# Reordered input projections for earlier attention, with query readiness tracked per row tile

A Trainium2 kernel in Tile, reviewed for correctness before it was run.

## The reference

~~~python
import jax, jax.numpy as jnp
from jax import lax
import numpy as np
D_MODEL = 1024
BATCH = 1
SEQ = 1024
DEPTH = 2
N_HEADS = 16
N_KV_HEADS = 2
HEAD_DIM = 64
GROUP = N_HEADS // N_KV_HEADS
ROT_DIM = HEAD_DIM // 4
ROPE_THETA = 500000.0
WINDOW = 128
BLOCK = 128
CONV_CH = D_MODEL // 2
CONV_WIDTH = 31
D_FF = -(-(8 * D_MODEL) // (3 * 256)) * 256
EPS = 1e-6
Q_W = N_HEADS * HEAD_DIM
KV_W = N_KV_HEADS * HEAD_DIM
IN_W = Q_W + 2 * KV_W + 2 * CONV_CH + 2 * D_MODEL
SPLITS = tuple(int(s) for s in np.cumsum([Q_W, KV_W, KV_W, CONV_CH, CONV_CH, D_MODEL])[:])
kernel_name = "hybrid_swa_sink_conformer_gated"
def rmsnorm(x, g):
    xf = x.astype(jnp.float32)
    y = xf * lax.rsqrt(jnp.mean(xf * xf, axis=-1, keepdims=True) + EPS)
    return (y * g.astype(jnp.float32)).astype(x.dtype)
def layernorm(x, g, b):
    xf = x.astype(jnp.float32)
    mu = jnp.mean(xf, axis=-1, keepdims=True)
    var = jnp.mean(jnp.square(xf - mu), axis=-1, keepdims=True)
    y = (xf - mu) * lax.rsqrt(var + EPS)
    return (y * g.astype(jnp.float32) + b.astype(jnp.float32)).astype(x.dtype)
def rope_tables(seq):
    inv_freq = ROPE_THETA ** (-jnp.arange(0, ROT_DIM, 2, dtype=jnp.float32) / ROT_DIM)
    ang = jnp.arange(seq, dtype=jnp.float32)[:, None] * inv_freq[None, :]
    return jnp.cos(ang), jnp.sin(ang)
def partial_rope(x, cos, sin):
    half = ROT_DIM // 2
    c = cos[None, :, None, :].astype(x.dtype)
    s = sin[None, :, None, :].astype(x.dtype)
    x1, x2, xp = x[..., :half], x[..., half:ROT_DIM], x[..., ROT_DIM:]
    return jnp.concatenate([x1 * c - x2 * s, x2 * c + x1 * s, xp], axis=-1)
def sliding_window_attention(q, k, v, sinks):
    B, T = q.shape[0], q.shape[1]
    nb = T // BLOCK
    qb = q.reshape(B, nb, BLOCK, N_KV_HEADS, GROUP, HEAD_DIM)
    def band(t):
        tp = jnp.pad(t, ((0, 0), (BLOCK, 0), (0, 0), (0, 0)))
        tp = tp.reshape(B, nb + 1, BLOCK, N_KV_HEADS, HEAD_DIM)
        return jnp.concatenate([tp[:, :-1], tp[:, 1:]], axis=2)
    kb, vb = band(k), band(v)
    scale = HEAD_DIM ** -0.5
    s = jnp.einsum('bnqkgd,bnskd->bnkgqs', qb, kb,
                   preferred_element_type=jnp.float32) * scale
    qi = jnp.arange(BLOCK)[:, None]
    sj = jnp.arange(2 * BLOCK)[None, :]
    rel = qi + BLOCK - sj
    kpos = jnp.arange(nb)[:, None, None] * BLOCK - BLOCK + sj
    mask = (rel >= 0) & (rel < WINDOW) & (kpos >= 0)
    s = jnp.where(mask[None, :, None, None], s, -jnp.inf)
    sink = sinks.astype(jnp.float32).reshape(N_KV_HEADS, GROUP)[None, None, :, :, None, None]
    m = jnp.maximum(jnp.max(s, axis=-1, keepdims=True), sink)
    p = jnp.exp(s - m)
    p = p / (jnp.sum(p, axis=-1, keepdims=True) + jnp.exp(sink - m))
    o = jnp.einsum('bnkgqs,bnskd->bnqkgd', p.astype(v.dtype), vb)
    return o.reshape(B, T, N_HEADS * HEAD_DIM)
def conformer_conv(u, ug, w_dw, b_dw, ln_g, ln_b, w_pw):
    a = u * jax.nn.sigmoid(ug)
    y = lax.conv_general_dilated(
        a, w_dw[:, None, :].astype(a.dtype), window_strides=(1,),
        padding=[(CONV_WIDTH - 1, 0)],
        dimension_numbers=('NWC', 'WIO', 'NWC'),
        feature_group_count=CONV_CH) + b_dw.astype(a.dtype)
    y = layernorm(y, ln_g, ln_b)
    y = jax.nn.silu(y)
    return jnp.einsum('btc,cd->btd', y, w_pw)
def setup_inputs(seed: int = 0) -> dict:
    key = jax.random.key(seed)
    ks = jax.random.split(key, 16)
    f32 = jnp.float32
    def nrm(k, shape, scale):
        return jax.random.normal(k, shape, f32) * scale
    return {
        "x": nrm(ks[0], (BATCH, SEQ, D_MODEL), 1.0),
        "norm_mix": 1.0 + nrm(ks[1], (DEPTH, D_MODEL), 0.02),
        "w_in": nrm(ks[2], (DEPTH, D_MODEL, IN_W), D_MODEL ** -0.5),
        "q_norm": 1.0 + nrm(ks[3], (DEPTH, HEAD_DIM), 0.02),
        "k_norm": 1.0 + nrm(ks[4], (DEPTH, HEAD_DIM), 0.02),
        "sinks": nrm(ks[5], (DEPTH, N_HEADS), 0.5),
        "conv_w": nrm(ks[6], (DEPTH, CONV_WIDTH, CONV_CH), CONV_WIDTH ** -0.5),
        "conv_b": nrm(ks[7], (DEPTH, CONV_CH), 0.02),
        "conv_ln_g": 1.0 + nrm(ks[8], (DEPTH, CONV_CH), 0.02),
        "conv_ln_b": nrm(ks[9], (DEPTH, CONV_CH), 0.02),
        "w_conv_out": nrm(ks[10], (DEPTH, CONV_CH, D_MODEL), CONV_CH ** -0.5),
        "w_out": nrm(ks[11], (DEPTH, D_MODEL, D_MODEL), D_MODEL ** -0.5),
        "norm_ffn": 1.0 + nrm(ks[12], (DEPTH, D_MODEL), 0.02),
        "w_gate_up": nrm(ks[13], (DEPTH, D_MODEL, 2 * D_FF), D_MODEL ** -0.5),
        "w_down": nrm(ks[14], (DEPTH, D_FF, D_MODEL), D_FF ** -0.5),
    }
def reference(x, norm_mix, w_in, q_norm, k_norm, sinks, conv_w, conv_b, conv_ln_g,
              conv_ln_b, w_conv_out, w_out, norm_ffn, w_gate_up, w_down):
    B, T = x.shape[0], x.shape[1]
    cos, sin = rope_tables(T)
    for l in range(DEPTH):
        h = rmsnorm(x, norm_mix[l])
        proj = jnp.einsum('btd,de->bte', h, w_in[l])
        q, k, v, u, ug, ga, gb = jnp.split(proj, SPLITS, axis=-1)
        q = q.reshape(B, T, N_HEADS, HEAD_DIM)
        k = k.reshape(B, T, N_KV_HEADS, HEAD_DIM)
        v = v.reshape(B, T, N_KV_HEADS, HEAD_DIM)
        q = partial_rope(rmsnorm(q, q_norm[l]), cos, sin)
        k = partial_rope(rmsnorm(k, k_norm[l]), cos, sin)
        a_out = sliding_window_attention(q, k, v, sinks[l])
        c_out = conformer_conv(u, ug, conv_w[l], conv_b[l], conv_ln_g[l],
                               conv_ln_b[l], w_conv_out[l])
        merged = jax.nn.sigmoid(ga) * a_out + jax.nn.sigmoid(gb) * c_out
        x = x + jnp.einsum('btd,de->bte', merged, w_out[l])
        h2 = rmsnorm(x, norm_ffn[l])
        gu = jnp.einsum('btd,df->btf', h2, w_gate_up[l])
        g, up = jnp.split(gu, 2, axis=-1)
        x = x + jnp.einsum('btf,fd->btd', jax.nn.silu(g) * up, w_down[l])
    return x
_drawn_inputs = setup_inputs
def setup_inputs(seed=0):
    import zlib
    import numpy as np
    out = dict(_drawn_inputs(seed))
    spreads = {}
    factors = {'norm_mix': 4.544,
     'q_norm': 8.0,
     'k_norm': 8.0,
     'sinks': 28.707,
     'conv_b': 3.132,
     'conv_ln_g': 5.149,
     'conv_ln_b': 5.727,
     'norm_ffn': 2.893}
    for name, (base, spread) in spreads.items():
        noise = np.random.default_rng([zlib.crc32(name.encode()), seed]).standard_normal(out[name].shape)
        drawn = base * np.exp(spread * noise) if base else spread * noise
        out[name] = __import__('jax').numpy.asarray(drawn.astype(out[name].dtype))
    for name, factor in factors.items():
        out[name] = (out[name] * factor).astype(out[name].dtype)
    return out
~~~

## The kernel before

This version passed the check below.

Parts that the change does not touch are left out, as marked.

~~~python
import heapq
import itertools
from contextlib import ExitStack
import numpy as np
import concourse.bass as bass
import concourse.tile as tile
from concourse import mybir
from concourse.masks import make_identity
from concourse._compat import with_exitstack
F32 = mybir.dt.float32
F32R = mybir.dt.float32r
U32 = mybir.dt.uint32
AF = mybir.ActivationFunctionType
ALU = mybir.AluOpType
AX = mybir.AxisListType
PSUM = bass.MemoryType.PSUM
DRAM = bass.MemoryType.DRAM
P = 128
T = 1024
D = 1024
DEPTH = 2
KD = D // P
NB = T // P
HD = 64
NH = 16
CC = 4
CW = 31
DFF = 2816
NF = DFF // P
EPS = 1e-6
NEG = -1.0e30
HALF = 512
V_GM = 0
V_GF = 8
V_GQ = 16
V_GK = 20
V_CB = 21
V_LG = 25
V_LB = 29
V_CWT = 33
V_SK = V_CWT + CC * CW
V_IN = V_SK + NH
NV = V_IN + 4 * 8
W_Q, W_K, W_V, W_U, W_UG, W_GA, W_GB = 0, 8, 9, 10, 14, 18, 26
@with_exitstack
def trunk(ctx, tc, xT, win, wcv, wout, wgu, wdn, vecs, cosT, sinT, cosQ, sinQ, outT):
    nc = tc.nc
    def pool(name, bufs=1, space=None, stack=None, side=None):
        kw = dict(name=name, bufs=bufs, reuse_waits="tile")
        if side is not None:
            kw["side"] = side
        if space is not None:
            kw["space"] = space
        if space is DRAM:
            kw.pop("reuse_waits")
        return (stack or ctx).enter_context(tc.tile_pool(**kw))
# ... lines 57 to 62 left out
    ident = cst.tile([P, P], F32, name="ident")
    make_identity(nc, ident)
    onesD = cst.tile([P, 1], F32, name="onesD")
    nc.gpsimd.memset(onesD, 1.0 / D)
    onesC = cst.tile([P, 1], F32, name="onesC")
    nc.gpsimd.memset(onesC, 1.0 / HALF)
    onesmat = cst.tile([P, P], F32, name="onesmat")
    nc.gpsimd.memset(onesmat, 1.0)
    meanmat = cst.tile([P, P], F32, name="meanmat")
    nc.gpsimd.memset(meanmat, 1.0 / HALF)
    blk1 = cst.tile([P, 2], F32, name="blk1")
# ... lines 74 to 76 left out
    mprev = cst.tile([P, P], F32, name="mprev")
# ... lines 78 to 80 left out
    mneg = cst.tile([P, P], F32, name="mneg")
# ... lines 82 to 84 left out
    mhalf = cst.tile([P, 16], F32, name="mhalf")
    nc.gpsimd.memset(mhalf, -0.5)
    vec = []
    for l in range(DEPTH):
        v = cst.tile([P, NV], F32, name=f"vec{l}")
# ... lines 90 to 94 left out
    for l in range(DEPTH):
        for j in INPROJ:
            wseq.append((win[l, j], KD * P))
        for i in range(8):
# ... lines 99 to 104 left out
    def fetch(limit=len(wseq)):
        limit = min(limit, wends[part[0]])
        while given[2] < limit and given[2] <= given[0] + AHEAD + 1:
            src, n = wseq[given[2]]
            raw = wp.tile([P, n], F32, tag="raw", bufs=WRAW, name="raw")
# ... lines 110 to 112 left out
        while given[1] < given[2] and given[1] <= given[0] + AHEAD:
            n = wseq[given[1]][1]
            raw = raws.pop(0)
            wh = wp.tile([P, n], F32R, tag="wh", bufs=WHI, name="wh")
            wl = wp.tile([P, n], F32R, tag="wl", bufs=WLO, name="wl")
# ... lines 118 to 127 left out
    def piece(src, n=HALF, eng=None):
        hi = fw.tile([P, n], F32R, tag="phi", bufs=NPC, name="phi")
        nc.scalar.copy(hi, src)
        lo = fw.tile([P, n], F32R, tag="plo", bufs=NPC, name="plo")
        (eng or nc.gpsimd).tensor_tensor(out=lo, in0=src, in1=hi.bitcast(F32), op=ALU.subtract)
        return hi, lo
    def wraw(src, n=KD * P):
        r = fw.tile([P, n], F32, tag="fraw", bufs=NRAW, name="fraw")
        nc.sync.dma_start(r, src)
        return r
    def fsum():
        return fw.tile([P, HALF], F32, tag="fs", bufs=4, name="fs")
    def stream(l):
        c0, c1 = slice(0, HALF), slice(HALF, 2 * HALF)
        sub = lambda o, a, b, op=ALU.subtract: nc.vector.tensor_tensor(out=o, in0=a, in1=b, op=op)
        for i, f in enumerate(FORD):
            g, u = wraw(wgu[l, f]), wraw(wgu[l, NF + f])
            if i < NCL:
# ... lines 146 to 163 left out
        for _, (a, ac), (b, bc) in DOWN:
            for p in range(NG):
                r = fw.tile([P, D], F32, tag="fraw", bufs=NRAW, name="fraw")
# ... lines 167 to 184 left out
    def after(n, fn):
        at(clock[0] + n, fn)
    busy = set()
    turn = [0]
    def when_free(bank, n, fn):
# ... lines 190 to 195 left out
    def tick():
        clock[0] += 1
        while events and events[0][0] <= clock[0]:
            heapq.heappop(events)[2]()
    def flush():
        while events:
            heapq.heappop(events)[2]()
    def mm3(ps, w, wc, x, first, last, ns=(0, 1)):
        wh, wl = w
        xh, xl = x
        for j, (a, b) in enumerate(((wh, xh), (wh, xl), (wl, xh))):
            for n in ns:
                sl = slice(n * HALF, (n + 1) * HALF)
                nc.tensor.matmul(ps[:, sl], a[:, wc], b[:, sl],
                                 start=first and j == 0, stop=last and j == 2)
    def pstile(wide=False):
        turn[0] = (turn[0] + 1) % 3 if wide else 0
        if wide and turn[0] == 2:
            return psm.tile([P, 4, 2 * P], F32, tag="S", bufs=1, name="ps").rearrange("p a b -> p (a b)")
        return psm.tile([P, T], F32, tag="ps", bufs=2, name="ps")
    def ps_pT(name):
        return psm.tile([P, HALF], F32, tag="pT", bufs=1, name=name)
    def ps_o(name):
        return psm.tile([P, HALF], F32, tag="po", bufs=1, name=name)
# ... lines 220 to 228 left out
    def t4(name):
        return tp.tile([P, T], F32, tag="t4", bufs=T4, name=name)
    def pair(tag_i):
        h = hlp.tile([P, T], F32R, tag="hl", bufs=16, name=f"h{tag_i}")
        l_ = hlp.tile([P, T], F32R, tag="hl", bufs=16, name=f"l{tag_i}")
# ... lines 234 to 257 left out
    def rsqrt_eps(pss, out):
        tmp = sm.tile([P, NB], F32, tag="rse", name="rse")
# ... lines 260 to 273 left out
    for l in range(DEPTH):
# ... lines 275 to 280 left out
        if l == 0:
# ... lines 282 to 288 left out
            xin = [ip.tile([P, T], F32, name=f"xi{e}") for e in range(KD)]
# ... lines 290 to 303 left out
        e64 = mp.tile([P, NB], F32, name="e64")
        R = mp.tile([P, T], F32, name="R")
        lsum = mp.tile([P, T], F32, name="lsum")
        yd = [dp.tile([P, T], F32, name=f"yd{l}_{c}") for c in range(CC)]
        zd = [dp.tile([P, T], F32, name=f"zd{l}_{c}") for c in range(CC)]
        mA = [dp.tile([P, T], F32, name=f"mA{l}_{i}") for i in range(8)]
        sB = [dp.tile([P, T], F32, name=f"sB{l}_{i}") for i in range(8)]
        qr = [dp.tile([2, 2, 8, 8, T], F32, name=f"qr{l}_{g}") for g in range(2)]
        qn = [dp.tile([2, 3 * P, T], F32, name=f"qn{l}_{g}") for g in range(2)]
        att = ExitStack()
        ap_ = pool("ap", 1, None, att)
        def norm_a():
            rtok = sm.tile([P, NB], F32, tag="rtok", name="rtok")
# ... lines 317 to 322 left out
        def tables(cos, sin):
            ts = [ap_.tile([P, T], F32, tag="A", bufs=AB, name=n) for n in ("ct", "st_")]
# ... lines 325 to 344 left out
        kh = [ap_.tile([P, T], F32R, name=f"kh{h}") for h in range(2)]
        kl = [ap_.tile([P, T], F32R, name=f"kl{h}") for h in range(2)]
        vv = ap_.tile([P, NB, 2, P], F32R, name="vv")
        def keys(ps):
# ... lines 349 to 356 left out
            f8 = sm.tile([P, 16], F32, tag="f8", name="f8")
            def norm():
                fk = sm.tile([P, 16], F32, tag="fk", name="fk")
                ssb = sm.tile([P, NB, 2], F32, tag="ssb", name="ssb")
# ... lines 361 to 412 left out
        def conv_g(c, ps):
# ... lines 414 to 416 left out
            a = ap_.tile([P, T + CW - 1], F32, tag="a", bufs=2, name="a")
# ... lines 418 to 420 left out
        def conv_taps():
            for c in range(CC):
                while c not in avals:
                    yield 0
                a = avals.pop(c)
                w0 = V_CWT + c * CW
                y = ap_.tile([P, T], F32, tag="y", bufs=YB, name="y")
# ... lines 428 to 433 left out
                    if j == CW - 1:
                        if c == 0:
                            nc.scalar.copy(lsum, y)
                        else:
                            nc.gpsimd.tensor_tensor(out=lsum, in0=lsum, in1=y, op=ALU.add)
                        nc.sync.dma_start(yd[c], y)
                    yield 1
            while True:
                yield 0
        taps = conv_taps()
        conv_done = [0]
        def tap(when):
            if next(taps):
                conv_done[0] += 1
                when += TS
            else:
                when += 0.5
            if conv_done[0] < CC * CW:
                at(when, lambda: tap(when))
            else:
                when_free('pT', LN1, ln_mean)
        def ln_mean():
            ys = {}
            def load(c):
                ys[c] = ap_.tile([P, T], F32, tag="a", bufs=2, name="y")
                nc.sync.dma_start(ys[c], yd[c])
            def mean(n):
                sl = slice(n * HALF, (n + 1) * HALF)
                pb = ps_pT("pmu")
                nc.tensor.matmul(pb, meanmat, lsum[:, sl], start=True, stop=True)
                nc.scalar.copy(lsum[:, sl], pb)
            def center(c):
                y = ys[c]
                nc.vector.tensor_tensor(out=y, in0=y, in1=lsum, op=ALU.subtract)
                sq = s2 if c == 0 else t4("sq")
                nc.scalar.activation(sq, y, AF.Square)
                nc.sync.dma_start(yd[c], y)
                if c > 0:
                    after(2, lambda: nc.vector.tensor_tensor(out=s2, in0=s2, in1=sq, op=ALU.add))
                if c < 2:
                    load(c + 2)
            def var():
                rln = sm.tile([P, NB], F32, tag="rln", name="rln")
                rsqrt_eps(tokmean(ps_o("pssl"), s2, onesC), rln)
                load(0)
                load(1)
                def spread():
                    dg = diag(rln)
                    for n in range(2):
                        when_free('pT', 1.5 + 2 * n, lambda n=n: bcast_half(ps_pT("pb"), dg, lsum, n))
                after(4, spread)
                for c in range(CC):
                    after(10 + LC[c], lambda c=c: out(c))
            def out(c):
                y = ys[c]
                nc.vector.tensor_tensor(out=y, in0=y, in1=lsum, op=ALU.mult)
                nc.scalar.activation(y, y, AF.Silu, bias=V(V_LB + c), scale=V(V_LG + c))
                nc.sync.dma_start(zd[c], y)
                if c < 2:
                    load(c + 2)
            s2 = ap_.tile([P, T], F32, tag="y", bufs=YB, name="s2")
            load(0)
            load(1)
            mean(0)
            when_free('pT', 2, lambda: mean(1))
            for c in range(CC):
                after(4 + LC[c], lambda c=c: center(c))
            when_free('po', 4 + LC[3] + 6, var)
        qready = {}
        ssq = {}
        qtab = []
        units_done = [0]
        def queries(t, ps):
            g, m = t // 4, t % 4
            gain = V(V_GQ + m)
            if t == 0:
                qtab.extend(tables(cosQ, sinQ))
            sq = t4("sqh")
            def store(*x):
                for w in range(2):
                    dst = qn[g][w, (m - 1) * P:m * P] if m else qr[g][w].rearrange("s h r t -> (s h r) t")
                    nc.sync.dma_start(dst, x[w])
            if m:
                hi, lo = (ap_.tile([P, T], F32R, tag=f"q{w}", bufs=1, name=f"q{w}") for w in "hl")
                nc.scalar.activation(hi, ps, AF.Copy, scale=gain)
                nc.scalar.activation(sq, ps, AF.Square)
                def rest():
                    nc.vector.scalar_tensor_tensor(out=lo, in0=ps, scalar=gain, in1=hi.bitcast(F32),
                                                   op0=ALU.mult, op1=ALU.subtract)
                    store(hi.bitcast(F32), lo.bitcast(F32))
                after(QL, rest)
            else:
                q32 = t4("q32")
                nc.scalar.activation(q32, ps, AF.Copy, scale=gain)
                nc.scalar.activation(sq, ps, AF.Square)
                rot = rope(q32, [(0, HD, HD), (HD, 0, HD)], qtab)
                def split():
                    rope_add(q32, rot)
                    hi = t4("q0h")
                    nc.scalar.copy(hi.bitcast(F32R), q32)
                    after(1.5, lambda: low(hi))
                def low(hi):
                    nc.vector.tensor_tensor(out=q32.bitcast(F32R), in0=q32, in1=hi, op=ALU.subtract)
                    store(hi, q32)
                after(QSP, split)
            def norm():
                pss = headnorm(sq, V(V_IN + 8 * m, 8), 8)
                if m == 0:
                    ssq[g] = sm.tile([P, NB, 8], F32, tag="ssq", bufs=2, name="ssq")
                    base = e64.unsqueeze(2).broadcast_to([P, NB, 8])
                else:
                    base = ssq[g]
                busy.add('po')
                def add():
                    nc.vector.tensor_tensor(out=ssq[g], in0=pss, in1=base, op=ALU.add)
                    busy.remove('po')
                    for i in ((), (0,), (1,), (2, 3))[m]:
                        factors(g, i)
                after(QN2, add)
            when_free('po', QN, norm)
        def factors(g, p):
            i = 4 * g + p
            if units_done[0] < 4 * (i - 1):
                after(1, lambda: factors(g, p))
                return
            fq = sm.tile([P, 16], F32, tag="fq", bufs=3, name="fq")
            nfq = sm.tile([P, 16], F32, tag="nfq", bufs=3, name="nfq")
            sr = sm.tile([P, NB, 2], F32, tag="sr", bufs=3, name="sr")
            own = ssq[g][:, :, 2 * p:2 * p + 2]
            fv = fq.rearrange("p (b h) -> p b h", h=2)
            nc.gpsimd.tensor_tensor(out=fv, in0=own, in1=mhalf.rearrange("p (b h) -> p b h", h=2), op=ALU.pow)
            qs = [ap_.tile([P, T], F32R, tag="qs", bufs=QSB, name=f"qs{h}") for h in range(2)]
            for h in range(2):
                hh = 2 * p + h
                for w in range(2):
                    q = qs[h].bitcast(F32)
                    nc.sync.dma_start(q[w * HD:w * HD + 16], qr[g][w, :, hh])
                    nc.sync.dma_start(q[w * HD + 16:(w + 1) * HD], qn[g][w, hh * 48:(hh + 1) * 48])
            def finish():
                nc.vector.tensor_scalar(out=nfq, in0=fq, scalar1=-1.0, scalar2=None, op0=ALU.mult)
                nc.vector.tensor_tensor(out=sr, in0=own, in1=fv, op=ALU.mult)
                nc.vector.tensor_tensor(
                    out=sr, in0=sr,
                    in1=V(V_SK + 2 * i, 2).unsqueeze(1).broadcast_to([P, NB, 2]), op=ALU.mult)
            after(4, finish)
            at(clock[0] + 5, lambda: qready.update({i: (fq, nfq, sr, qs)}))
        def units():
            n = units_done[0]
            if n // 4 not in qready:
                after(0.5, units)
                return
            unit_s(n // 4, n % 4)
            units_done[0] += 1
            if n < 31:
                after(SP, units)
        Av = {}
        def unit_s(i, j):
            fq, nfq, sr, qs = qready[i]
            hk = i // 4
            if j == 0:
                Av[i] = ap_.tile([P, T], F32, tag="A", bufs=AB, name="A")
            S = psm.tile([P, 4, 2 * P], F32, tag="S", bufs=1, name="S")
            for n in range(4):
                b, h = 2 * j + n // 2, n % 2
                qb = qs[h][:, b * P:(b + 1) * P]
                c0 = P if b == 0 else 0
                ks = slice(b * P - P + c0, (b + 1) * P)
                nc.tensor.matmul(S[:, n, c0:], qb, kh[hk][:, ks], start=True, stop=False)
                nc.tensor.matmul(S[:, n, c0:], qb, kl[hk][:, ks], start=False, stop=True)
            sc = ap_.tile([P, 4, P + 1], F32, tag="sc", bufs=SCB, name="sc")
            nc.gpsimd.tensor_copy(sc[:, :, P], sr[:, 2 * j:2 * j + 2].rearrange("p b h -> p (b h)"))
            f0 = 2 if j == 0 else 0
            nc.scalar.copy(sc[:, f0:, 0:P], S[:, f0:, P:])
            den = sm.tile([P, 4], F32, tag="den", bufs=3, name="den")
            def top():
                if j == 0:
                    nc.vector.tensor_tensor(out=sc[:, 0:2, 0:P], in0=S[:, 0:2, P:],
                                            in1=mneg.unsqueeze(1).broadcast_to([P, 2, P]), op=ALU.add)
                nc.vector.copy_predicated(
                    sc[:, f0:, 0:P], mprev.bitcast(U32).unsqueeze(1).broadcast_to([P, 4 - f0, P]),
                    S[:, f0:, 0:P])
                mx = sm.tile([P, 4], F32, tag="mx", name="mx")
                nc.vector.tensor_reduce(out=mx, in_=sc, axis=AX.X, op=ALU.max)
                nm = sm.tile([P, 4], F32, tag="nm", name="nm")
                nc.vector.tensor_tensor(out=nm, in0=mx, in1=nfq[:, 4 * j:4 * j + 4], op=ALU.mult)
                for n in range(4):
                    nc.scalar.activation(sc[:, n], sc[:, n], AF.Exp, bias=nm[:, n:n + 1],
                                         scale=fq[:, 4 * j + n:4 * j + n + 1], accum_out=den[:, n:n + 1])
            def norm():
                ri = sm.tile([P, 4], F32, tag="ri", name="ri")
# ... lines 624 to 629 left out
        def unit_t(i, j, sc):
# ... lines 631 to 634 left out
            ph = ap_.tile([P, 4, P], F32R, tag="ph", bufs=1, name="ph")
            nc.scalar.copy(ph, pt)
            pl = ap_.tile([P, 4, P], F32R, tag="pl", bufs=1, name="pl")
            after(0.6, lambda: masks(i, j, pt, ph, pl))
        def masks(i, j, pt, ph, pl):
# ... lines 640 to 642 left out
            for k, src in enumerate((ph, pl)):
                mo = ap_.tile([P, 4, P], F32R, tag=f"mo{k}", bufs=1, name="mo")
# ... lines 645 to 650 left out
        def unit_o(i, j, own, prv):
            hk = i // 4
            A = Av[i]
            busy.add('po')
            po = ps_o("po")
            for bi in range(2):
                b = 2 * j + bi
                terms = [(b, own[0]), (b, own[1])]
                if b > 0:
                    terms += [(b - 1, prv[0]), (b - 1, prv[1])]
                for n, (kb, pm) in enumerate(terms):
                    nc.tensor.matmul(po[:, bi * 2 * P:(bi + 1) * 2 * P], vv[:, kb, hk, :],
                                     pm[:, 2 * bi:2 * bi + 2].rearrange("p n q -> p (n q)"),
                                     start=n == 0, stop=n == len(terms) - 1)
            pov = po.rearrange("p (b h q) -> p b h q", b=2, h=2)
            sh = sm.tile([P, 2, P], F32, tag="sh", bufs=1, name="sh")
            nc.scalar.copy(sh[0:HD], pov[HD:P, :, 0, :])
            nc.scalar.copy(sh[HD:P], pov[0:HD, :, 1, :])
            av = A[:, 2 * j * P:(2 * j + 2) * P].rearrange("p (b q) -> p b q", b=2)
            def add():
                for h in range(2):
                    hs = slice(h * HD, (h + 1) * HD)
                    nc.vector.tensor_tensor(out=av[hs], in0=pov[hs, :, h, :], in1=sh[hs], op=ALU.add)
                busy.remove('po')
                done_o.add((i, j))
            after(1.2, add)
        gheld = {}
        def gate(ps):
            g = t4("g")
            nc.vector.tensor_tensor(out=g, in0=ps, in1=R, op=ALU.mult)
            nc.scalar.activation(g, g, AF.Sigmoid)
            return g
        done_o = set()
        def mul_a(i):
            if (i, 3) not in done_o:
                after(1, lambda: mul_a(i))
                return
            g = gheld.pop(i)
            nc.gpsimd.tensor_tensor(out=g, in0=g, in1=Av.pop(i), op=ALU.mult)
            nc.sync.dma_start(mA[i], g)
        wk, wv = next_w(), next_w()
        psk = pstile()
        psv = psm.tile([P, 4, 2 * P], F32, tag="S", bufs=1, name="psv").rearrange("p a b -> p (a b)")
        both = ((wk, psk), (wv, psv))
        steps = [(k, (0, 1), both) for k in range(KD)]
        if l > 0:
            steps = [(k, (0, 1), both) for k in range(4, KD)] + [(k, (0,), both) for k in range(4)]
            steps += [(k, (1,), (x,)) for x in both for k in range(4)]
        for i, (k, ns, wps) in enumerate(steps):
            for w, ps in wps:
                mm3(ps, w, slice(k * P, (k + 1) * P), xs[k], i == 0, k == steps[-1][0], ns)
            if i < 7:
                tick()
        after(0 if l else NA, norm_a)
        dve = ExitStack()
        dve.enter_context(tc.manual_schedule(engines={mybir.EngineType.DVE}))
        keys(psk)
        tick()
        def project(j):
            ps = inproj()
            if j < W_K:
                queries(j, ps)
            elif W_U <= j < W_UG:
                conv_u(j - W_U, ps)
            elif W_UG <= j < W_GA:
                conv_g(j - W_UG, ps)
            elif W_GA <= j < W_GB:
                gheld[j - W_GA] = gate(ps)
                mul_a(j - W_GA)
            else:
                nc.sync.dma_start(sB[j - W_GB], gate(ps))
        for idx, j in enumerate(INPROJ[2:-TAIL]):
            if idx == 0:
                after(NV_, lambda: values(psv))
            project(j)
            if idx == 1:
                tap(clock[0] + 2)
            if j == W_Q + 1:
                after(S0, units)
            tick()
        while events:
            tick()
        assert conv_done[0] == CC * CW
        dve.close()
        att.close()
        zp_s = ExitStack()
        zp = pool("zp", 1, None, zp_s)
        zs = []
        for c in range(CC):
            z = zp.tile([P, T], F32, tag="z", bufs=4, name="z")
            nc.sync.dma_start(z, zd[c])
            zh = zp.tile([P, T], F32R, name=f"zh{c}")
            nc.scalar.copy(zh, z)
            zl = zp.tile([P, T], F32R, name=f"zl{c}")
            nc.vector.tensor_tensor(out=zl, in0=z, in1=zh.bitcast(F32), op=ALU.subtract)
            zs.append((zh, zl))
        for j in INPROJ[-TAIL:]:
            project(j)
            tick()
        ms = []
        for i in range(8):
            ga = zp.tile([P, T], F32, tag="ga", bufs=3, name="ga")
            nc.sync.dma_start(ga, mA[i])
            gb = zp.tile([P, T], F32, tag="gb", bufs=3, name="gb")
            nc.sync.dma_start(gb, sB[i])
            ps = dense(zs, True)
            nc.vector.tensor_tensor(out=gb, in0=ps, in1=gb, op=ALU.mult)
            nc.vector.tensor_tensor(out=gb, in0=gb, in1=ga, op=ALU.add)
            ms.append(split_plain(gb, f"m{i}"))
        zp_s.close()
        mix.close()
        lft = ExitStack()
        fw = pool("fw", 1, None, lft)
        fstream = stream(l)
        xst = ExitStack()
        xp = pool("xp", 1, None, xst)
        xacc = [xp.tile([P, T], F32, name=f"xa{e}") for e in range(KD)]
        xsp = [dp.tile([P, T], F32, name=f"xs{l}_{e}") for e in range(KD)]
        actd = [dp.tile([P, T], F32, name=f"act{l}_{f}") for f in range(NF)]
        tdn = [dp.tile([P, T], F32, name=f"td{l}_{f}") for f in range(NF)]
        sdn = [dp.tile([P, D], F32, name=f"sd{l}_{f}") for f in range(NF)]
        for e in range(KD):
            nc.sync.dma_start(xacc[e], xT[e] if l == 0 else xnx[e])
            ps = dense(ms, True)
            if e >= KD - 3:
                ahead(2 * (e - KD + 4))
            nc.vector.tensor_tensor(out=xacc[e], in0=xacc[e], in1=ps, op=ALU.add)
            nc.sync.dma_start(xsp[e], xacc[e])
            tick()
        rgt.close()
        psx.close()
        rgt = ExitStack()
        psf = ExitStack()
        fps = pool("fps", 1, PSUM, psf)
        def bank(name="b"):
            return fps.tile([P, HALF], F32, tag="b", bufs=8, name=name)
        def prod(ps, a, ai, bh, bl, first, last):
            ah, al = a
            for j, (w, x) in enumerate(((ah, bh), (ah, bl), (al, bh))):
                nc.tensor.matmul(ps, w[:, ai * P:(ai + 1) * P], x, start=first and j == 0,
                                 stop=last and j == 2, skip_group_check=True)
        def prod4(ps, a, b, first, last):
            for k in range(4):
                prod(ps, a, k, b[0][:, k], b[1][:, k], first and k == 0, last and k == 3)
        bp = pool("bp", 1, None, rgt, "right")
        B = {}
        for n in ("11", "21", "22"):
            B[n] = [bp.tile([P, 4, HALF], F32R, name=f"B{n}{w}") for w in "hl"]
        acc = t4("acc")
        b12 = ExitStack()
        b12p = pool("b12", 1, None, b12, "right")
        B["12"] = [b12p.tile([P, 4, HALF], F32R, name=f"B12{w}") for w in "hl"]
# ... lines 803 to 815 left out
        R = fp.tile([P, T], F32, name="R")
        def fnorm():
            rtok = sm.tile([P, NB], F32, tag="rtok", name="rtok")
# ... lines 819 to 863 left out
        def block_sums(p, when):
            lo, up = (fq.tile([P, D], F32, tag=f"dw{k}", bufs=1, name="dw") for k in range(2))
# ... lines 866 to 876 left out
        for n in ("t1", "t2", "t3", "t4"):
            B[n] = [btp.tile([P, 4, HALF], F32R, name=f"B{n}{w}") for w in "hl"]
        for f in FORD[:NCL]:
# ... lines 880 to 883 left out
            for m in range(2):
                bs = [bank(), bank()]
                held.append(bs)
                for kk in range(2):
                    a = next_p()
                    for k in range(4):
                        for n in range(2):
                            bb = B[f"{1 + kk}{1 + n}"]
                            prod(bs[n], a, k, bb[0][:, k], bb[1][:, k], kk == 0 and k == 0, kk == 1 and k == 3)
                        tick()
            gu = [t4("g"), t4("u")]
            for m, bs in enumerate(held):
                for n, sl in enumerate((h0, h1)):
                    nc.vector.tensor_tensor(out=gu[m][:, sl], in0=bs[n], in1=R[:, sl], op=ALU.mult)
            finish(f, *gu)
        b12.close()
        fq = pool("fq", 1, None, fst)
        def half(name):
            return fq.tile([P, HALF], F32, tag="c", bufs=4, name=name)
        dve = ExitStack()
        dve.enter_context(tc.manual_schedule(engines={mybir.EngineType.DVE}))
        add = lambda o, x, y, op=ALU.add: nc.vector.tensor_tensor(out=o, in0=x, in1=y, op=op)
        for i, f in enumerate(FORD):
            if i < NCL:
                continue
# ... lines 909 to 954 left out
        if not last:
            wp = pool("w", 1, None, rgt, "right")
            hlp = pool("hl", 1, None, rgt, "right")
            xnx = [dp.tile([P, T], F32, name=f"xn{e}") for e in range(KD)]
# ... lines 959 to 962 left out
        us = [da.tile([P, HALF], F32, name=f"us{e}") for e in range(4)]
        u3 = [da.tile([P, HALF], F32, name=f"u3{e}") for e in range(4)]
        begun = set()
        def half_of(e, n):
            x = da.tile([P, HALF], F32, tag="x", bufs=6, name="x")
            nc.sync.dma_start(x, xsp[e][:, hv[n]])
            return x
        def done(e, n, x):
# ... lines 971 to 977 left out
            nc.vector.scalar_tensor_tensor(out=l_, in0=x, scalar=g, in1=h.bitcast(F32),
                                           op0=ALU.mult, op1=ALU.subtract)
            if n not in begun:
                begun.add(n)
                nc.scalar.activation(acc[:, hv[n]], x, AF.Square)
            else:
                nc.scalar.activation(x, x, AF.Square)
                nc.vector.tensor_tensor(out=acc[:, hv[n]], in0=acc[:, hv[n]], in1=x, op=ALU.add)
        def evict(name, e, b):
            add = lambda o, x, y, op=ALU.add: nc.vector.tensor_tensor(out=o, in0=x, in1=y, op=op)
            if name == "p1":
                nc.scalar.copy(us[e], b)
            elif name == "p6":
                add(us[e], b, us[e])
            elif name == "p7":
                add(u3[e], b, us[e])
            elif name == "p2":
                x = left[e]
                add(x, x, b)
                done(e, 0, x)
            elif name == "p5":
                x = left[e]
                add(x, x, u3[e])
                add(x, x, b)
                done(e + 4, 1, x)
            elif name == "p4":
                x = left[e]
                add(x, x, b, ALU.subtract)
                done(e + 4, 0, x)
            else:
                x = left[e]
                add(x, x, b)
                done(e, 1, x)
        left = {}
        for n, (name, _, _) in enumerate(DOWN):
            bs = bk[4 * (n % 2):4 * (n % 2) + 4]
            go, end = name not in ("p2", "p3"), name not in ("p1", "p5")
            fl = FL if name == "p3" else 1
            for p in range(NG - fl):
                w, a = next_p(), next_p()
                for e in range(4):
                    prod(bs[e], w, e, a[0], a[1], go and p == 0, False)
                if 1 <= p < 5 and name in HALVES:
                    up, n = HALVES[name]
                    left[p - 1] = half_of(p - 1 + up, n)
                if 4 <= p < 8 and name in ("p3", "p4"):
                    x, u = left[p - 4], us[p - 4] if name == "p3" else u3[p - 4]
                    nc.vector.tensor_tensor(out=x, in0=x, in1=u, op=ALU.add)
            wa = [(next_p(), next_p()) for _ in range(fl)]
            for e in range(4):
                for i, (w, a) in enumerate(wa):
                    prod(bs[e], w, e, a[0], a[1], False, end and i == fl - 1)
                evict(name, e, bs[e])
                tick()
        dst.close()
        lft.close()
        psf.close()
NG = NF // 2
FORD = [f for p in range(NG) for f in (p, p + NG)]
DOWN = [("p1", (0, (0, 0)), (0, (0, 0))), ("p6", (1, (0, 0)), (1, (1, 1))), ("p2", (0, (1, 0)), (0, (1, 0))),
        ("p7", (1, (0, 1)), (1, (0, 1))), ("p5", (1, (1, 1)), (1, (0, 0))), ("p4", (0, (1, 1)), (1, (1, 0))),
        ("p3", (1, (1, 0)), (0, (1, 1)))]
HALVES = {"p2": (0, 0), "p5": (4, 1), "p4": (4, 0), "p3": (0, 1)}
NCL = 2
NPC = 7
PAHEAD = 5
NRAW = 4
FL = 3
_u = [W_U + c for c in range(CC)]
_ug = [W_UG + c for c in range(CC)]
_ga = [W_GA + i for i in range(8)]
_gb = [W_GB + i for i in range(8)]
INPROJ = [W_K, W_V, _u[0], _ug[0], 0, 4, 1, _u[1], _ug[1], 2, _gb[0], 3, _u[2], _ug[2], _ga[0], 5, _ga[1],
          _u[3], _ug[3], 6, _ga[2], 7, _gb[1], _ga[3], _gb[2], _ga[4], _gb[3], _gb[4], _ga[5], _gb[5],
          _ga[6], _ga[7], _gb[6], _gb[7]]
_E = mybir.EngineType
MAN = {_E.PE}
AB = 2
AHEAD = 1
TD, AD = 9, 5.5
S0 = 14
YB = 2
QL, QN2 = 1.5, 1.5
SP = 5.6
TAIL = 2
T1, T2, SCB = 2.2, 4.5, 2
QSP = 7
TS = 1.42
LN1 = 7
LC = (0, 2, 7, 9)
NA = 2
NV_ = 7
FN = 6
QN = 5
QSB = 4
WRAW, WHI, WLO, T4 = 2, 3, 2, 4
def _tables():
    inv = (500000.0 ** (-np.arange(0, 16, 2) / 16)).astype(np.float32)
    ang = np.arange(T, dtype=np.float32)[:, None] * inv[None, :]
    c = np.cos(ang.astype(np.float64)).astype(np.float32).T
    s = np.sin(ang.astype(np.float64)).astype(np.float32).T
    ct = np.ones((P, T), np.float32)
    st = np.zeros((P, T), np.float32)
    for o in (0, HD):
        ct[o:o + 8] = c
        ct[o + 8:o + 16] = c
        st[o:o + 8] = -s
        st[o + 8:o + 16] = s
    cq, sq = np.tile(c, (16, 1)), np.tile(s, (16, 1))
    sq[:HD] *= -1
    return ct, st, cq, sq
def _query_rows():
    r = np.arange(NH * HD).reshape(2, 8, HD)
    out = []
    for g in range(2):
        out.append(r[g][:, :16].reshape(8, 2, 8).transpose(1, 0, 2).ravel())
        out.append(r[g][:, 16:].ravel())
    return np.concatenate(out)
def _tiles(w, k, n):
    L = w.shape[0]
    return np.ascontiguousarray(
        w.reshape(L, k, P, n, P).transpose(0, 3, 2, 1, 4).reshape(L, n, P, k * P))
def _layout(i):
    i = {k: np.asarray(v) for k, v in i.items()}
    vecs = np.zeros((DEPTH, P, NV), np.float32)
    rows = _query_rows()
    for l in range(DEPTH):
        v = vecs[l]
        v[:, V_GM:V_GM + 8] = i["norm_mix"][l].reshape(8, P).T
        v[:, V_GF:V_GF + 8] = i["norm_ffn"][l].reshape(8, P).T
        for m in range(4):
            v[:, V_GQ + m] = i["q_norm"][l][rows[m * P:(m + 1) * P] % HD]
            v[:, V_IN + 8 * m:V_IN + 8 * m + 8] = rows[m * P:(m + 1) * P, None] // HD == np.arange(8)
        v[:, V_GK] = np.tile(i["k_norm"][l], 2)
        v[:, V_CB:V_CB + CC] = i["conv_b"][l].reshape(CC, P).T
        v[:, V_LG:V_LG + CC] = i["conv_ln_g"][l].reshape(CC, P).T
        v[:, V_LB:V_LB + CC] = i["conv_ln_b"][l].reshape(CC, P).T
        v[:, V_CWT:V_CWT + CC * CW] = i["conv_w"][l].reshape(CW, CC, P).transpose(2, 1, 0).reshape(P, CC * CW)
        v[:, V_SK:V_SK + NH] = np.broadcast_to(i["sinks"][l][None, :], (P, NH))
    ct, st, cq, sq = _tables()
    win = i["w_in"].copy()
    win[:, :, :NH * HD] = win[:, :, rows]
    return dict(
        xT=np.ascontiguousarray(i["x"][0].T).reshape(KD, P, T),
        win=_tiles(win, KD, 34),
        wcv=_tiles(i["w_conv_out"], CC, 8),
        wout=_tiles(i["w_out"], KD, 8),
# ... lines 1125 to 1128 left out
def kernel(**inputs):
# ... lines 1130 to 1134 left out
    for name, a in arrays.items():
        args[name] = nc.dram_tensor(name, a.shape, F32, kind="ExternalInput").ap()
    args["outT"] = nc.dram_tensor("outT", (KD, P, T), F32, kind="ExternalOutput").ap()
# ... lines 1138 to 1142 left out
~~~

## The change

The change lets the attention units start sooner by projecting query tiles 1, 0 and 4 directly after the keys and values, and by spreading the convolution and gate projections behind them. Query tiles may now finish in any order. A head pair is released once every row tile it draws on has both been stored to DRAM and been added to the sum of squares. The convolution taps start from their own gate projection instead of a fixed loop index.

~~~diff
--- before.py
+++ after.py
@@ -502,18 +502,29 @@
         qready = {}
         ssq = {}
         qtab = []
         units_done = [0]
+        half_done = set()
+        arrived_q = [set(), set()]
+        def arrived(g, m):
+            if (g, m) not in half_done:
+                half_done.add((g, m))
+                return
+            arrived_q[g].add(m)
+            for i, need in enumerate(({0, 1}, {0, 1, 2}, {0, 2, 3}, {0, 3})):
+                if m in need and need <= arrived_q[g]:
+                    factors(g, i)
         def queries(t, ps):
             g, m = t // 4, t % 4
             gain = V(V_GQ + m)
-            if t == 0:
+            if m == 0 and not qtab:
                 qtab.extend(tables(cosQ, sinQ))
             sq = t4("sqh")
             def store(*x):
                 for w in range(2):
                     dst = qn[g][w, (m - 1) * P:m * P] if m else qr[g][w].rearrange("s h r t -> (s h r) t")
                     nc.sync.dma_start(dst, x[w])
+                arrived(g, m)
             if m:
                 hi, lo = (ap_.tile([P, T], F32R, tag=f"q{w}", bufs=1, name=f"q{w}") for w in "hl")
                 nc.scalar.activation(hi, ps, AF.Copy, scale=gain)
                 nc.scalar.activation(sq, ps, AF.Square)
@@ -537,19 +548,18 @@
                     store(hi, q32)
                 after(QSP, split)
             def norm():
                 pss = headnorm(sq, V(V_IN + 8 * m, 8), 8)
-                if m == 0:
+                if g not in ssq:
                     ssq[g] = sm.tile([P, NB, 8], F32, tag="ssq", bufs=2, name="ssq")
                     base = e64.unsqueeze(2).broadcast_to([P, NB, 8])
                 else:
                     base = ssq[g]
                 busy.add('po')
                 def add():
                     nc.vector.tensor_tensor(out=ssq[g], in0=pss, in1=base, op=ALU.add)
                     busy.remove('po')
-                    for i in ((), (0,), (1,), (2, 3))[m]:
-                        factors(g, i)
+                    arrived(g, m)
                 after(QN2, add)
             when_free('po', QN, norm)
         def factors(g, p):
             i = 4 * g + p
@@ -722,11 +732,11 @@
         for idx, j in enumerate(INPROJ[2:-TAIL]):
             if idx == 0:
                 after(NV_, lambda: values(psv))
             project(j)
-            if idx == 1:
+            if j == W_UG:
                 tap(clock[0] + 2)
-            if j == W_Q + 1:
+            if {W_Q, W_Q + 1} <= set(INPROJ[2:idx + 3]) and j in (W_Q, W_Q + 1):
                 after(S0, units)
             tick()
         while events:
             tick()
@@ -1046,11 +1056,11 @@
 _u = [W_U + c for c in range(CC)]
 _ug = [W_UG + c for c in range(CC)]
 _ga = [W_GA + i for i in range(8)]
 _gb = [W_GB + i for i in range(8)]
-INPROJ = [W_K, W_V, _u[0], _ug[0], 0, 4, 1, _u[1], _ug[1], 2, _gb[0], 3, _u[2], _ug[2], _ga[0], 5, _ga[1],
-          _u[3], _ug[3], 6, _ga[2], 7, _gb[1], _ga[3], _gb[2], _ga[4], _gb[3], _gb[4], _ga[5], _gb[5],
-          _ga[6], _ga[7], _gb[6], _gb[7]]
+INPROJ = [W_K, W_V, 1, 0, 4, _u[0], _ug[0], 2, _u[1], 3, _ug[1], _ga[0], _u[2], 5, _ug[2], _ga[1], 6, _gb[0], _ga[2],
+          7, _ga[3], _u[3], _ug[3], _ga[4], _gb[1], _gb[2], _ga[5], _gb[3], _gb[4], _ga[6], _gb[5], _ga[7],
+          _gb[6], _gb[7]]
 _E = mybir.EngineType
 MAN = {_E.PE}
 AB = 2
 AHEAD = 1
~~~

## The check

The check is the build for the chip, then a run in the instruction-level simulator with its race detector on. The run must end, and the outputs must be finite and agree with the reference within bounds. The ways it can end:

A. it passes
B. a data race: two accesses to the same memory (SBUF, PSUM or DRAM) that nothing orders, a PSUM bank conflict among them
C. a semaphore race: a wait that different increments can meet, or an increment or clear that is not ordered with a wait and can change what the wait sees
D. deadlock or hang: instructions wait on each other for ever, whether the build finds the cycle, the simulator stops, or the run times out
E. NaN or inf turns up in an output or on the way
F. wrong values: finite, but they differ from the reference by more than the check allows
G. a read of memory that was never written or still holds another tile's data, or an access out of bounds
H. the build refuses the kernel: no space, an operand or instruction that the hardware rules do not allow, or a check of the builder such as low-precision accumulation
I. the chip stops the program with an error

## The review, before the run

**Pair dependencies.** The non-rotary rows of a group are 8 heads × 48, cut into tiles of 128.
- Pair 0 uses rows 0–95 (m=1). Pair 1 uses 96–191 (m=1,2). Pair 2 uses 192–287 (m=2,3). Pair 3 uses 288–383 (m=3). Every pair also needs m=0.
- This matches `({0, 1}, {0, 1, 2}, {0, 2, 3}, {0, 3})`.

**Counts in `arrived`.** Each (g, m) gets exactly two calls, one from `store` and one from `add`.
- The second call adds m once, so each pair fires once, when its last member arrives.
- Arrival order is 1,0,2,3 for g=0 and 0,1,2,3 for g=1. Pairs therefore still fire as 0,1,2,3, which suits the rotating `fq`, `sr` and `qs` slots.
- The emitted DMA writes to `qn`/`qr` always precede the `qs` loads, so tracking orders them.

**`ssq`.** `if g not in ssq` adds `e64` once per group.
- `busy` on `po` keeps one add ahead of the next norm.
- A later tile adds exact zeros to a completed pair's heads, because the `V_IN` indicator is 0 there. An early read of `own` is therefore final.

**Table and list.** `m == 0 and not qtab` loads at t=0, before t=4. `INPROJ` still has 34 distinct entries, and `wseq` is built from it, so weights follow the new order. The units condition is true only at j=0, so `units` starts once.

**Slots under fixed DVE order** (estimate: about 8 ticks per projection, since `inproj` is not shown; E1 is the eviction of t=0).
- `A`, two slots: Av[i+2]'s first DVE write must follow the DVE op of `gate` for ga_i, or DVE waits on itself.
- The m=0 store lands near E1+9, `qready[0]` near E1+14 and unit 0 near E1+15. Units step about 6 ticks, with a pause until t=2 is ready near E1+45.
- Units 8, 12, 16, 20, 24 and 28 start near 69, 93, 117, 141, 165 and 189. Gates ga0–ga5 fall at 64, 96, 120, 136, 160 and 184.
- Av's write trails its unit by roughly 10–16 ticks, so every gate comes first. The query tables are last read near E1+8, before Av[0].
- `a`, two slots: a0's taps end about 46 ticks after ug0, and a2 is written at 64. a1's end at about 90, and a3 is written at 128.
- `qh`/`ql`, one slot each: uses are at least 16 ticks apart.
- `t4`, four slots: t=0 and t=4 were adjacent before too. u1 and u2 now presumably stay live across one query tile, giving about three live tiles.
- `qs`, four slots: the guard `units_done[0] < 4 * (i - 1)` is unchanged.

**PSUM.** `po` and `pT` keep their `busy` protocol, and `S` still follows `psv`, which `values` reads during projection 0. No new bank sharing appears.

**Late convolution.** The taps end about 24 ticks later, so layernorm partly runs in `while events: tick()`. That drain precedes `att.close()`, and the assertion on 124 taps holds.

**Least trusted place.** The start of the mixer deserves the least trust. Query 0 is evicted about 16 ticks after the keys instead of 24, and unit 0 comes about 31 ticks after instead of 54.
- The key rope, norm and broadcast must have emitted `kh` and `kl` by then, or the first score matmul reads unwritten memory.
- Key tiles still in `t4` while q32, sqh and the rotated copy arrive could close a cycle through ordered DVE and PE.
- `values` reads R at about +8, so that similar norm-and-broadcast chain takes about 6 ticks. Keys should be done near +20, which leaves margin.
- - `e64`, first read by a query tile near +15, comes from the same early norm.

**Numerics.** Only the order of adding squares changes.

Chances: A 64%, B 3%, C 1%, D 19%, E 1%, F 3%, G 5%, H 3%, I 1%.

Forecast: A

## The result

The version passed the check.

## An earlier try

An earlier version of this change produced NaN or inf:

~~~text
NonfiniteError: qr0_0_228 has 16384 nan elements, 100%
~~~

From that version to this one:

~~~diff
--- before.py
+++ after.py
@@ -497,29 +497,39 @@
             mean(0)
             when_free('pT', 2, lambda: mean(1))
             for c in range(CC):
                 after(4 + LC[c], lambda c=c: center(c))
             when_free('po', 4 + LC[3] + 6, var)
         qready = {}
         ssq = {}
         qtab = []
         units_done = [0]
-        normed = [set(), set()]
+        half_done = set()
+        arrived_q = [set(), set()]
+        def arrived(g, m):
+            if (g, m) not in half_done:
+                half_done.add((g, m))
+                return
+            arrived_q[g].add(m)
+            for i, need in enumerate(({0, 1}, {0, 1, 2}, {0, 2, 3}, {0, 3})):
+                if m in need and need <= arrived_q[g]:
+                    factors(g, i)
         def queries(t, ps):
             g, m = t // 4, t % 4
             gain = V(V_GQ + m)
             if m == 0 and not qtab:
                 qtab.extend(tables(cosQ, sinQ))
             sq = t4("sqh")
             def store(*x):
                 for w in range(2):
                     dst = qn[g][w, (m - 1) * P:m * P] if m else qr[g][w].rearrange("s h r t -> (s h r) t")
                     nc.sync.dma_start(dst, x[w])
+                arrived(g, m)
             if m:
                 hi, lo = (ap_.tile([P, T], F32R, tag=f"q{w}", bufs=1, name=f"q{w}") for w in "hl")
                 nc.scalar.activation(hi, ps, AF.Copy, scale=gain)
                 nc.scalar.activation(sq, ps, AF.Square)
                 def rest():
                     nc.vector.scalar_tensor_tensor(out=lo, in0=ps, scalar=gain, in1=hi.bitcast(F32),
                                                    op0=ALU.mult, op1=ALU.subtract)
                     store(hi.bitcast(F32), lo.bitcast(F32))
                 after(QL, rest)
@@ -542,22 +552,19 @@
                 if g not in ssq:
                     ssq[g] = sm.tile([P, NB, 8], F32, tag="ssq", bufs=2, name="ssq")
                     base = e64.unsqueeze(2).broadcast_to([P, NB, 8])
                 else:
                     base = ssq[g]
                 busy.add('po')
                 def add():
                     nc.vector.tensor_tensor(out=ssq[g], in0=pss, in1=base, op=ALU.add)
                     busy.remove('po')
-                    normed[g].add(m)
-                    for i, need in enumerate(({0, 1}, {0, 1, 2}, {0, 2, 3}, {0, 3})):
-                        if m in need and need <= normed[g]:
-                            factors(g, i)
+                    arrived(g, m)
                 after(QN2, add)
             when_free('po', QN, norm)
         def factors(g, p):
             i = 4 * g + p
             if units_done[0] < 4 * (i - 1):
                 after(1, lambda: factors(g, p))
                 return
             fq = sm.tile([P, 16], F32, tag="fq", bufs=3, name="fq")
             nfq = sm.tile([P, 16], F32, tag="nfq", bufs=3, name="nfq")
~~~

## Which parts matter

Each of these was run through the same check:

- the change without its part at lines 509 to 509 (from `if t == 0:`) of the kernel before: passed the check

## Why

The riskiest place is the path of a query tile through DRAM. `store` writes `qr`/`qn` with `nc.sync.dma_start(dst, x[w])`. `factors` loads them back with `nc.sync.dma_start(q[w * HD:w * HD + 16], qr[g][w, :, hh])` and its `qn` twin. Tile's tracking orders a load behind a store only if the store comes earlier in emitted order. Emitted order follows the event clock, so the question is which callback runs first.

The constants give the answer. For m=1 to 3 the store runs at `QL` = 1.5 ticks and the sum of squares is added at `QN + QN2` = 6.5 at the earliest. For m=0 the store waits for `QSP` + 1.5 = 8.5 ticks, about two ticks after an add that found `po` free. The add is therefore a safe signal for m=1 to 3, and can come too early for m=0.

In the kernel before, this did not matter. Its table `((), (0,), (1,), (2, 3))[m]` released nothing on m=0, and tile 1 was projected two places after tile 0. The new `INPROJ` projects tile 1 before tile 0, so m=0 completes pair 0.

The earlier try had this order but recorded only the add, in `normed[g].add(m)`. Its NaN fits the arithmetic: `qr0_0` is layer 0, group 0, and one load `qr[g][w, :, hh]` covers 2·8·1024 = 16384 elements, the number reported at 100%. The load was emitted before the store and read DRAM that had never been written. The guard `units_done[0] < 4 * (i - 1)` could not delay it, since for pair 0 the bound is -4.

The passing version differs from that try only in the readiness bookkeeping. `store` now ends with `arrived(g, m)`, `add` calls `arrived(g, m)` too, and a tile counts only on the second call. Whichever half is later, both precede `factors`. Waiting on the store alone would break the other way (not run): m=2 would release pair 1 at 1.5 ticks, before its squares were in `ssq[g]`. The scale would then be finite but wrong.

The sum of squares has its own order dependence. With m=1 first in group 0, `if g not in ssq` creates the tile and adds `e64` once. The old `if m == 0` would have looked up `ssq[0]` before it existed and failed while the kernel was being traced (not run).

The need sets match the layout. Heads of 48 rows over tiles of 128 give pairs {1}, {1, 2}, {2, 3} and {3}, plus m=0 for the rotary rows. The order of completion is still pair 0 to 3 in each group.

The part with `m == 0 and not qtab` is not what makes this version pass. With `if t == 0:` put back, the version still passed, because tile 0 still precedes tile 4.

The moved starts of `tap` and `units` look equally uncritical, since both poll (`while c not in avals: yield 0`, `after(0.5, units)`). Keeping their old conditions was not run.

The evidence does not settle how much slack the fixed DVE order has over the slots `A`, `a`, `t4` and `qs`. The pass shows that this order closes no cycle. It also does not show how early `kh` and `kl` are finished before the first score matmul.

## On a chip

The store and the later load of `qr` and `qn` both go through `nc.sync`. The Trainium skill's page "DMA: Bandwidth & Descriptors" says that a shared queue does not order a read behind an earlier write, so on a chip the pair rests on the completion wait that Tile derives from emitted order. No chip run is shown, so whether the earlier attention start saves time there is open.

## The review in hindsight

The forecast was right. The deciding step was "Each (g, m) gets exactly two calls, one from `store` and one from `add`", followed by "The emitted DMA writes to `qn`/`qr` always precede the `qs` loads, so tracking orders them." This is exactly what separates the passing version from the try that produced NaN.

The review stated this in two lines without the numbers that show why it matters, though the conclusion did not depend on them. It placed the m=0 store "near E1+9" but did not set it against the add, which `QN` and `QN2` put at E1+6.5 at the earliest. That comparison shows why the add alone is not enough, and why the reordering of tiles 1 and 0 makes m=0 the critical one.

It gave least trust to the key chain and the mixer start instead, and 19% to a deadlock. The earlier failure lay in the query store path. The reading of `m == 0 and not qtab` as harmless agrees with the run that left it out.

## What to carry to other kernels

When work is reordered, look for releases that relied on the old order: a signal that was late enough for one producer may come before another producer's last write. Here the add followed the store for three of the four row tiles and preceded it for the fourth, and the new order made that fourth tile the last of the two that pair 0 of group 0 draws on. List every write a consumer depends on, compute the earliest tick at which each is emitted, and check that the release waits for all of them, whichever comes last. Tile's tracking cannot order a load behind a store that has not been emitted yet.
